# A change to a kernel

A Trainium2 kernel in Tile for eight cores. Each change is traced through the code before it is run; then its result is given, and at the end why.

## The inputs

From the reference program:

~~~python
D_MODEL = 1024
BATCH = 1
SEQ = 512
DEPTH = 1
NSA_HEADS = 8
NSA_KV_GROUPS = 2
NSA_REP = NSA_HEADS // NSA_KV_GROUPS
NSA_HEAD_DIM = 64
CMP_LEN = 32
CMP_STRIDE = 16
SLC_LEN = 64
SLC_TOPK = 8
WIN_LEN = 512
Q_BLK = 128
SEL_Q_BLK = 64
FORCE_SCORE = 1.0e4
NEG = -1.0e30
GDN_HEADS = 4
GDN_HEAD_DIM = 128
GDN_CONV = 4
GDN_CHUNK = 64
FFN_DIM = 2816
FFN_CONV = 3
DEEPNORM_ALPHA = (2.0 * DEPTH) ** 0.25
DEEPNORM_BETA = (8.0 * DEPTH) ** -0.25
LN_EPS = 1e-5
RMS_EPS = 1e-6
NSA_Q_W = NSA_HEADS * NSA_HEAD_DIM
NSA_KV_W = NSA_KV_GROUPS * NSA_HEAD_DIM
GDN_W = GDN_HEADS * GDN_HEAD_DIM
IN_WIDTHS = (NSA_Q_W, NSA_KV_W, NSA_KV_W, NSA_KV_W, NSA_KV_W, NSA_KV_W, NSA_KV_W,
             3 * NSA_HEADS, 3 * GDN_W, GDN_HEADS, GDN_HEADS, GDN_W, 2 * D_MODEL)
IN_WIDTH = sum(IN_WIDTHS)
kernel_name = "nsa_gdn_gated_hybrid_deepnorm"
~~~

The reference program's inputs, by name, type and shape, before any split over the cores:

~~~text
x: bfloat16 [1, 512, 1024]
w_in: bfloat16 [1, 1024, 5408]
nsa_cmp_pos: bfloat16 [1, 2, 32, 64]
nsa_cmp_w1: bfloat16 [1, 2, 2048, 64]
nsa_cmp_w2: bfloat16 [1, 2, 64, 64]
w_nsa_out: bfloat16 [1, 512, 1024]
gdn_conv_w: bfloat16 [1, 4, 1536]
gdn_a_log: bfloat16 [1, 4]
gdn_dt_bias: bfloat16 [1, 4]
gdn_norm_w: bfloat16 [1, 128]
w_gdn_out: bfloat16 [1, 512, 1024]
w_o: bfloat16 [1, 1024, 1024]
ln1_g: bfloat16 [1, 1024]
ln1_b: bfloat16 [1, 1024]
ffn_w_up: bfloat16 [1, 1024, 5632]
ffn_conv_w: bfloat16 [1, 3, 5632]
ffn_w_down: bfloat16 [1, 2816, 1024]
ln2_g: bfloat16 [1, 1024]
ln2_b: bfloat16 [1, 1024]
~~~

## The kernel

This version passes the check below. Parts that the changes do not touch are left out, as marked.

~~~python
import ml_dtypes
import numpy as np
import concourse.bass as bass
from concourse import mybir
BF = mybir.dt.bfloat16
F32 = mybir.dt.float32
AL = mybir.AluOpType
AF = mybir.ActivationFunctionType
AX = mybir.AxisListType.X
RG = [list(range(8))]
NEG = -1.0e30
ALPHA = 2.0 ** 0.25
LN_EPS = 1e-5
RMS_EPS = 1e-6
O_Q, O_CK, O_CV, O_SK, O_SV, O_WK, O_WV = 0, 512, 640, 768, 896, 1024, 1152
O_G, O_GQ, O_GK, O_GV, O_B, O_D, O_GG, O_M = 1280, 1304, 1816, 2328, 2840, 2844, 2848, 3360
from concourse.kernels.custom_comms.operand import get_peer_info
from concourse.libnrt import PhysicalAddress, logical_to_physical_core_id
def input_shard_spec():
    return {}
def _constants():
    i = np.arange(128)
# ... lines 23 to 37 left out
    mc = np.where(t[:, None] >= end[None, :], 0.0, NEG)
    cols.append(mc.reshape(4, 128, 31).transpose(1, 0, 2).reshape(128, 124))
    cols.append((p <= f) * 1.0)
    cols.append((p > f) * 1.0)
    cb = np.concatenate(cols, axis=1).astype(ml_dtypes.bfloat16)
    pair = ((p % 64) == (f % 64)) / 1024.0
    valid = (np.arange(4)[None, :] * 128 + i[:, None] >= 31) * 1.0
    cf = np.concatenate([(p <= f) * 1.0, (p > f) * 1.0, np.ones((128, 128)), pair, valid], axis=1)
    def krows(pos):
        lo = pos % 256
        return np.stack([lo, pos - lo, np.ones_like(pos), np.ones_like(pos)])
    ka = np.concatenate([krows(t), krows(end)], axis=1).astype(ml_dtypes.bfloat16)
    qa = []
    for h in range(8):
        s = 2.0 ** -(h + 1)
        qa.append(np.stack([np.full(512, s), np.full(512, s), -s * (t % 256), -s * (t - t % 256)]))
    qa = np.stack(qa).astype(ml_dtypes.bfloat16)
    return cb, cf.astype(np.float32), ka, qa
def kernel(tc, ins, outs):
    nc = tc.nc
    out = outs[0]
    V, S, G, T = nc.vector, nc.scalar, nc.gpsimd, nc.tensor
# ... lines 60 to 63 left out
    qa_d = nc.inline_tensor(qa_np, name="qad")
    pid = nc.partition_id()
    ds = bass.ds
    x = ins["x"][0]
    w_in = ins["w_in"][0].rearrange("(t p) d -> p t d", p=128)
    cnt = [0]
    with (
        tc.sbuf_pool(name="sb0", bufs=1) as sb0,
        tc.psum_pool(name="pp", bufs=8) as pp,
        nc.allow_non_contiguous_dma(reason="small strided parameter loads"),
    ):
        pool = [sb0]
        def st(shape, dt, name, bufs=None, tag=None):
            if tag:
                return pool[-1].tile(shape, dt, name=name, tag=tag, bufs=bufs)
            return pool[-1].tile(shape, dt, name=name)
        def ps(shape=(128, 512), dt=F32):
            cnt[0] += 1
            return pp.tile(list(shape), dt, name=f"ps{cnt[0]}", tag="ps")
        def ld(dst, src):
            return nc.sync.dma_start(out=dst, in_=src)
        def lg(dst, src):
            return nc.gpsimd.dma_start(out=dst, in_=src)
        def act_set(name):
            tc.keep_in_program_order(S.preload_act_table_set(name))
        def gated(inst, gate):
            tc.add_manual_dep(inst.ins if hasattr(inst, "ins") else inst, gate.ins.name if hasattr(gate, "ins") else gate.name,
                              mybir.DependencyInfo(mybir.DependencyClass.Sync, mybir.DependencyReason.DATA),
                              reason="hold until the gate has run")
        def after(inst, gate):
            tc.add_manual_dep(inst.ins, gate.ins.name if hasattr(gate, "ins") else gate.name,
                              mybir.DependencyInfo(mybir.DependencyClass.NoSync, mybir.DependencyReason.SCHED_ONLY),
                              reason="same engine, later")
            return inst
        def act_set_after(name, gate):
            gated(S.preload_act_table_set(name), gate)
        cb = st([128, cb_np.shape[1]], BF, "cb")
        wO1 = st([128, 8, 1024], BF, "wO1")
        wO = st([128, 8, 1024], BF, "wO")
        wU = st([128, 8, 704], BF, "wU")
        wD = st([128, 8, 3, 1024], BF, "wD")
        lnp = st([128, 4, 512], BF, "lnp")
        xres = st([128, 512], BF, "xres")
        cJ = st([128, 128], F32, "cJ")
        cvf = st([34, 128], BF, "cvf")
        df = st([128, 6, 128], BF, "df")
        cwf = st([128, 34], F32, "cwf")
        eps_ln = st([128, 1], F32, "eps_ln")
# ... lines 112 to 117 left out
        wzf = st([128, 512], F32, "wzf")
        xe = [st([128, 8, 128], BF, f"xe{c}") for c in range(4)]
        uR = [st([128, 8, 64], BF, f"ur{m}") for m in range(3)]
        y2 = [st([128, 256], BF, f"y2{q}") for q in range(2)]
        NM = (128, 128, 96)
        hhs = {}
        early = tc.sbuf_pool(name="sb1", bufs=1)
        pool.append(early.__enter__())
        xn = st([128, 4, 1024], BF, "xn")
        xr = x.rearrange("(t p) d -> p t d", p=128)
        ld(cb[:, 0:128], cb_d[:, 0:128])
        for t in range(4):
            ld(xn[:, t, :], xr[:, t, :])
        arm = pid // 4
        wA = st([128, 8, 128], BF, "wA")
        colA = nc.sync.snap((pid % 4) * 128 + arm * O_GK)
        for k in range(0, 8, 4):
            ld(wA[:, k:k + 4, :], w_in[:, k:k + 4, ds(colA, 128)])
        hd = nc.sync.snap(pid % 4)
        gcw = ins["gdn_conv_w"][0]
        cwb = st([128, 12], BF, "cwb")
        ld(cwb[:, 0:4], gcw[:, ds(512 + hd * 128, 128)].rearrange("k p -> p k"))
        wN5 = st([128, 8, 5], BF, "wN5")
        ld(wN5[:], w_in[:, :, ds(O_B + hd, 5)])
        cI, cOne, cMU, cML, cMN, cMT, cB32, cO64, cO128 = (cb[:, 128 * j:128 * (j + 1)] for j in range(9))
        cMC = cb[:, 1152:1276]
        cTri = cb[:, 1276:1404]
        cSL = cb[:, 1404:1532]
        V.memset(eps_ln[:], LN_EPS)
        V.memset(wz[:], 0.0)
        G.memset(wzf[:], 0.0)
        def warm(n, gate=None, cols=512):
            p = ps()
            for _ in range(n):
                w_ = T.matmul(p[:, 0:cols], lhsT=wz[:, 0:128], rhs=wz[:, 0:cols], start=True, stop=True)
                if gate is not None:
                    gated(w_, gate)
        warm(9)
        def fl(t):
            return t[:].rearrange("p n s -> p (n s)")
        xT = st([128, 8, 512], BF, "xT")
        def transpose_x():
            for k in range(8):
                p = ps((128, 512), BF)
                for t in range(4):
                    T.transpose(p[:, 128 * t:128 * t + 128], xn[:, t, 128 * k:128 * k + 128], cI)
                if k % 2 or k == 6:
                    last = V.tensor_copy(xT[:, k, :], p[:])
                else:
                    S.copy(xT[:, k, :], p[:])
            return last
        def projT(w, c0, m):
            p = ps()
            for k in range(8):
                T.matmul(p[0:m, :], lhsT=w[:, k, c0:c0 + m], rhs=xT[:, k, :], start=k == 0, stop=k == 7)
            return p
        fcw = ins["ffn_conv_w"][0]
        wo_v = ins["w_o"][0].rearrange("(t p) d -> p t d", p=128)
        wu_v = ins["ffn_w_up"][0].rearrange("(t p) d -> p t d", p=128)
        wd_v = ins["ffn_w_down"][0].rearrange("(r c) d -> c r d", c=352)
        def load_down(m, gate, rs=((0, 4), (4, 8))):
            n = 128 if m < 2 else 96
            for r, r2 in rs:
                d = ld(wD[0:n, r:r2, m, :], wd_v[128 * m:128 * m + n, r:r2, :])
                if gate is not None:
                    gated(d, gate)
        def load_lnp(j0, gate=None):
            for j in (j0, j0 + 1):
                for i in range(2):
                    d = ld(lnp[64 * i:64 * i + 64, j, :],
                           ins[("ln1_g", "ln1_b", "ln2_g", "ln2_b")[j]][0:1, 512 * i:512 * i + 512].to_broadcast([64, 512]))
                    if gate is not None:
                        gated(d, gate)
        def shared_loads():
            small = []
            for i in range(2):
                small.append((xres[64 * i:64 * i + 64, :], x[ds(pid * 64, 64), 512 * i:512 * i + 512]))
            small.append((cJ[:], cf_d[:, 384:512]))
            for j, nme in enumerate(("ln1_g", "ln1_b")):
                small.append((cvf[18 + 8 * j:26 + 8 * j, :], ins[nme][0].rearrange("(k p) -> k p", p=128)))
            for m in range(3):
                n = 128 if m < 2 else 96
                for b in range(2):
                    c = 6 * m + 3 * b
                    small.append((cvf[c:c + 3, 0:n], fcw[:, ds(2816 * b + pid * 352 + m * 128, n)]))
            big = []
            for i, nme in enumerate(("w_nsa_out", "w_gdn_out")):
                big.append((wO1[:, 4 * i:4 * i + 4, :], ins[nme][0].rearrange("(r p) d -> p r d", p=128)))
            for k in range(0, 8, 4):
                big.append((wO[:, k:k + 4, :], wo_v[:, k:k + 4, :]))
            for i in range(2):
                big.append((wU[:, :, 352 * i:352 * i + 352], wu_v[:, :, ds(2816 * i + pid * 352, 352)]))
            for j, (d_, s_) in enumerate(big):
                ld(d_, s_)
                if 0 < j:
                    for d2, s2 in small[4 * j - 4:4 * j]:
                        ld(d2, s2)
            load_lnp(0)
            load_down(0, None, ((0, 2),))
        V.memset(cvf[:], 0.0)
        def nsa_arm(cc):
            p4 = nc.sync.snap(pid % 4)
            p4g = nc.gpsimd.snap(pid % 4)
            grp = nc.sync.snap(p4 // 2)
            transpose_x()
            wS = st([128, 8, 128], BF, "wS")
            ld(wS[:, :, 0:64], w_in[:, :, ds(O_SK + grp * 64, 64)])
            ld(wS[:, :, 64:128], w_in[:, :, ds(O_WK + grp * 64, 64)])
            lg(cb[:, 128:512], cb_d[:, 128:512])
            wN = st([128, 8, 146], BF, "wN")
            ld(wN[:, :, 0:64], w_in[:, :, ds(O_SV + grp * 64, 64)])
            ld(wN[:, :, 64:128], w_in[:, :, ds(O_WV + grp * 64, 64)])
            ld(wN[:, :, 128:146], w_in[:, :, ds(O_G + p4 * 2, 18)])
            wB = st([128, 8, 128], BF, "wB")
            ld(wB[:, :, 0:64], w_in[:, :, ds(O_CK + grp * 64, 64)])
            ld(wB[:, :, 64:128], w_in[:, :, ds(O_CV + grp * 64, 64)])
            w1 = st([128, 32, 128], BF, "w1")
            V.memset(w1[0:64, :, 64:128], 0.0)
            V.memset(w1[64:128, :, 0:64], 0.0)
            for i in range(2):
                ld(w1[64 * i:64 * i + 64, :, 64 * i:64 * i + 64],
                   ins["nsa_cmp_w1"][0, i].rearrange("(l d) o -> d l o", d=64))
            wM = st([128, 8, 384], BF, "wM")
            ld(wM[:, :, 0:256], w_in[:, :, ds(O_M + p4 * 256, 256)])
            ld(wM[:, :, 256:384], w_in[:, :, ds(O_GG + p4 * 128, 128)])
            shared_loads()
            qTs = [st([68, 512], BF, f"qT{h}") for h in range(2)]
            ksT = st([68, 512], BF, "ksT")
            kwT = st([68, 512], BF, "kwT")
            kcT = st([68, 31], BF, "kcT")
            for h in range(2):
                lg(qTs[h][64:68, :], qa_d[ds(p4g * 2 + h, 1), :, :].rearrange("a b c -> (a b) c"))
            lg(ksT[64:68, :], ka_d[:, 0:512])
            lg(kwT[64:68, :], ka_d[:, 0:512])
            lg(kcT[64:68, :], ka_d[:, 512:543])
            lg(cb[:, 1152:1276], cb_d[:, 1152:1276])
            w2 = st([128, 64], BF, "w2")
            lg(w2[:], ins["nsa_cmp_w2"][0].rearrange("i d o -> (i d) o"))
            posn = st([32, 2, 64], BF, "posn")
            lg(posn[:], ins["nsa_cmp_pos"][0].rearrange("i l d -> l i d"))
# ... lines 258 to 271 left out
            OFF = {0: (0, 0), 1: (0, 128), 2: (1, 0), 3: (2, 0)}
            pn = {}
            def scores(h, b):
                sp = [ps((128, w)) for w in (384, 384, 512)]
                P = st([128, 1280], BF, f"P{h}{b}")
# ... lines 277 to 287 left out
            def norm(h, b):
                V.reciprocal(den[:, h, b, :], den[:, h, b, :])
                V.tensor_tensor(den[:, h, b, :], den[:, h, b, :], sgt[:, :, 8 * ((b + 1) % 3) + h], AL.mult)
                for q in range(4):
                    V.tensor_scalar(dgm[:, h, b, 128 * q:128 * q + 128], cI, den[:, h, b, q:q + 1], None, AL.mult)
            evd = [None]
            def flip(h, b):
# ... lines 295 to 301 left out
                e = st([128, 1280], BF, f"e{h}{b}")
                S.copy(e[:, 0:512], tp[0][:])
                evd[0] = V.tensor_copy(e[:, 512:1024], tp[1][:])
                S.copy(e[:, 1024:1280], tp[2][:])
                return [e[:, o_:o_ + w_] for o_, w_ in ((0, 512), (512, 384), (1024, 256), (896, 128))]
            def weigh(h, b, e, first, last=False):
                for k in (range(3, -1, -1) if last else range(4)):
                    w_ = T.matmul(otp[64 * h:64 * h + 64, 128 * k:512], lhsT=vex[:, k, b, :], rhs=e[k],
                                  start=first and k == 0, stop=last and k == 0)
                return w_
            def merge(c):
                p = projT(wM, 128 * c, 128)
                return S.activation(gT[:, :, c, :], p[:].rearrange("p (s t) -> p s t", s=8), AF.Tanh, scale=0.5)
            nwp = ps((128, 1), BF)
            T.transpose(nwp[:], nwr[:], cI[0:1, 0:1])
# ... lines 317 to 321 left out
            for t in range(4):
# ... lines 323 to 325 left out
                V.tensor_copy(vex[:, t, :, :], p[:, 0:128].rearrange("p (b d) -> p b d", b=2))
                S.copy(graw[:, t, :], p[:, 128:146])
            S.activation(graw[:], graw[:], AF.Tanh, scale=0.5)
            sgt = st([128, 4, 18], F32, "sgt")
# ... lines 330 to 339 left out
            kcv = st([128, 512], BF, "kcv")
            S.copy(kcv[:], p[:])
            kcw = st([128, 32, 31], BF, "kcw")
            for l in range(2):
# ... lines 344 to 378 left out
            for h in range(2):
                T.matmul(p[:, 124 * h:124 * h + 124], lhsT=cI, rhs=cMC, start=True, stop=False)
                for q in range(4):
                    o_ = 124 * h + 31 * q
                    T.matmul(p[:, o_:o_ + 31], lhsT=qTs[h][:, 128 * q:128 * q + 128], rhs=kcT[:], start=False, stop=q == 3)
            pv = p[:].rearrange("p (q n) -> p q n", n=31)
            nmc = st([128, 8], F32, "nmc")
# ... lines 386 to 398 left out
            weigh(1, 0, e, True)
            gated(cc.rebase(), pcx)
            gated(merge(1), pcx)
            p = projT(wM, 256, 128)
# ... lines 403 to 407 left out
            for h in range(2):
# ... lines 409 to 411 left out
                ec = st([31, 512], BF, f"ec{h}")
                S.copy(ec[:], p[:])
                Pc[h] = ec
            weigh(1, 1, e, False)
            for h in range(2):
                pvl = T.matmul(otp[64 * h:64 * h + 64, :], lhsT=vce[:], rhs=Pc[h][:], start=False, stop=True)
            warm(64, pvl, 64)
            S.copy(oT[:, :, :], otp[:].rearrange("p (s t) -> p s t", s=8))
        def gdn_arm(cc):
            hd = nc.sync.snap(pid % 4)
            hg_ = nc.gpsimd.snap(pid % 4)
            act_set("silu_and_others")
            xlast = transpose_x()
            wG = st([128, 8, 256], BF, "wG")
            wM = st([128, 8, 256], BF, "wM")
            for j, o in ((1, O_GQ), (2, O_GV)):
                ld(wG[:, :, 128 * j - 128:128 * j], w_in[:, :, ds(o + hd * 128, 128)])
            ld(wM[:], w_in[:, :, ds(O_M + 1024 + hd * 256, 256)])
            lg(cb[:, 128:], cb_d[:, 128:])
            al2 = st([128, 2], BF, "al2")
            lg(al2[:, 0:1], ins["gdn_a_log"][0:1, ds(hg_, 1)].to_broadcast([128, 1]))
            lg(al2[:, 1:2], ins["gdn_dt_bias"][0:1, ds(hg_, 1)].to_broadcast([128, 1]))
            for j, o in ((1, 0), (2, 1024)):
                lg(cwb[:, 4 * j:4 * j + 4], gcw[:, ds(o + hg_ * 128, 128)].rearrange("k p -> p k"))
            cf = st([128, 384], F32, "cf")
            lg(cf[:], cf_d[:, 0:384])
# ... lines 438 to 445 left out
            def diag_taps(j, eng):
                cwc = eng.tensor_copy(cw[:, 4 * j:4 * j + 4], cwb[:, 4 * j:4 * j + 4])
                if eng is V:
                    gated(cwc, xlast)
                for i in range(4 * j, 4 * j + 4):
                    eng.tensor_scalar(dg[:, i, :], cI, cw[:, i:i + 1], None, AL.mult)
# ... lines 452 to 455 left out
            def proj(j):
                p = ps()
                w, c0 = (wG, 128 * j - 128) if j else (wA, 0)
                for k in range(8):
                    T.matmul(p[:], lhsT=w[:, k, c0:c0 + 128], rhs=xT[:, k, :], start=k == 0, stop=k == 7)
                    if k == 8 - 3 * j:
                        yield
                if j == 2:
                    yield
                S.copy(hqs[j][:, 3:515], p[:])
                yield
            def conv(j):
                p2 = ps()
                for i in range(4):
                    T.matmul(p2[:], lhsT=dg[:, 4 * j + i, :], rhs=hqs[j][:, i:i + 512], start=i == 0, stop=i == 3)
                return p2
            for _ in proj(0):
                pass
# ... lines 474 to 483 left out
            S.activation(gth[:], graw[:, :, 0], AF.Tanh, scale=0.5)
            p = conv(0)
            pq = proj(1)
            next(pq)
# ... lines 488 to 528 left out
            def gate_steps(c, eng):
                p = ps()
                for k in range(8):
                    T.matmul(p[:], lhsT=wM[:, k, 128 * c:128 * c + 128], rhs=xT[:, k, :], start=k == 0, stop=k == 7)
                    if k % 2:
                        yield
                pv = p[:].rearrange("p (s t) -> p s t", s=8)
                if eng is S:
                    S.copy(gT[:, :, c, :], pv)
                else:
                    V.tensor_copy(gT[:, :, c, :], pv)
                yield
            for _ in pq:
                pass
            f0 = gate_steps(0, S)
            next(f0)
            next(f0)
            fg = gate_steps(1, S)
            dN = st([128, 4, 128], BF, "dN")
# ... lines 548 to 552 left out
            for n in range(4):
                c = slice(128 * n, 128 * n + 128)
                T.matmul(gpm[:, c], lhsT=gk[:, c], rhs=gk[:, c], start=True, stop=True)
            S.activation(fl(dN), p[:], AF.Exp)
            cqp = conv(1)
            pv_ = proj(2)
            next(pv_)
# ... lines 560 to 562 left out
            N = st([128, 4, 128], BF, "N")
# ... lines 564 to 572 left out
            def b4(m, n=4):
                return m.unsqueeze(1).to_broadcast([128, n, 128])
            grp = []
            for a in range(2):
                h = slice(2 * a, 2 * a + 2)
                P = st([128, 2, 128], BF, f"P{a}_0", 2, f"P{a}")
                V.tensor_tensor(P[:], N[:, h, :], b4(cB32, 2), AL.mult)
                PT = st([128, 2, 128], BF, f"PT{a}_0", 2, f"PT{a}")
                V.tensor_tensor(PT[:], ntp[:, 256 * a:256 * a + 256].rearrange("p (n s) -> p n s", n=2), b4(cB32, 2), AL.mult)
                Z = st([128, 2, 128], BF, f"Z{a}_0", 3, f"Z{a}")
                V.tensor_tensor(Z[:], PT[:], b4(cI, 2), AL.add)
                grp.append([P, PT, Z])
            No = []
            for j, m in enumerate((cO64, cO128)):
                o = st([128, 4, 128], BF, f"No{j}")
                G.tensor_tensor(o[:], N[:], b4(m), AL.mult)
                No.append(o)
            def mm2(p, a, b):
                for n in range(2):
                    T.matmul(p[:, 128 * n:128 * n + 128], lhsT=a[:, n, :], rhs=b[:, n, :], start=True, stop=True)
            def acc2(p, z, a, b):
                T.matmul(p[:, 0:256], lhsT=cI, rhs=fl(z), start=True, stop=False)
                for n in range(2):
                    T.matmul(p[:, 128 * n:128 * n + 128], lhsT=a[:, n, :], rhs=b[:, n, :], start=False, stop=n == 1)
            def cp(eng, o, i):
                if eng is S:
                    return S.copy(o, i)
                return V.tensor_copy(o, i)
            def sig_silu(e, p, nme):
                sg = st([128, 512], BF, "sg" + nme)
                S.activation(sg[:], e[:], AF.Exp, scale=-1.0)
                c = st([128, 512], BF, "c" + nme)
                V.tensor_tensor(c[:], p[:], sg[:], AL.mult)
                return c
            dl = st([128, 12], F32, "dl")
            ee = st([128, 12], F32, "ee")
# ... lines 609 to 614 left out
            def natural(src):
                p = ps((128, 512), BF)
                for n in range(4):
                    T.transpose(p[:, 128 * n:128 * n + 128], src[:, 128 * n:128 * n + 128], cI)
                return p
            for lev in range(4):
                nxt = []
                for a in range(2):
                    P, PT, Z = grp[a]
# ... lines 624 to 628 left out
                    if lev < 3:
                        p2 = ps((128, 256))
                        mm2(p2, P, PT)
                        PT2 = st([128, 2, 128], BF, f"PT{a}_{lev + 1}", 2, f"PT{a}")
                        cp(S, fl(PT2), p2[:])
                    nxt.append((P2, PT2))
                if lev == 0:
                    next(pv_)
                if lev == 1:
                    cvp = conv(2)
                if lev == 2:
                    sgq = st([128, 512], BF, "sgq")
# ... lines 641 to 645 left out
                    for n in range(4):
                        for i in range(2):
                            T.matmul(pd[:, 128 * n:128 * n + 128], lhsT=slh[:, i, n, :], rhs=cTri, start=False, stop=n == 3 and i == 1)
                if lev == 3:
                    next(fg)
                    next(fg)
                for a in range(2):
                    Z = grp[a][2]
# ... lines 654 to 656 left out
                    Z2 = st([128, 2, 128], BF, f"Z{a}_{lev + 1}", 3, f"Z{a}")
                    zcp = cp(S if a == 0 else V, fl(Z2), p3[:])
                    grp[a] = [P2, PT2, Z2]
                if lev == 0:
# ... lines 661 to 689 left out
            def merge_head(j):
                mid = []
                for a in range(2):
                    Z = zs[a]
# ... lines 694 to 696 left out
                    X = st([128, 2, 128], BF, f"X{a}_{j}")
                    xc = cp(V, fl(X), p1[:])
                    p2 = ps((128, 256), BF)
                    for n in range(2):
                        T.transpose(p2[:, 128 * n:128 * n + 128], Z[:, n, :], cI)
                    Tn = st([128, 2, 128], BF, f"T{a}_{j}")
                    cp(S, fl(Tn), p2[:])
                    mid.append((X, Tn))
                return mid, xc
            def merge_tail(j, mid):
                for a in range(2):
                    X, Tn = mid[a]
                    p3 = ps((128, 256))
                    acc2(p3, zs[a], Tn, X)
                    Z2 = st([128, 2, 128], BF, f"Zm{a}_{j}", 3, f"Z{a}")
                    zc = cp(S if a == 0 else V, fl(Z2), p3[:])
                    zs[a] = Z2
                return zc
            mid, xc = merge_head(0)
            S.activation(fl(dT), pd[:], AF.Exp)
            gated(V.tensor_tensor(cvv[:], cvp[:], ev[:], AL.mult), xc)
            apm = ps()
            for n in range(4):
                c = slice(128 * n, 128 * n + 128)
                T.matmul(apm[:, c], lhsT=gk[:, c], rhs=cq[:, c], start=True, stop=True)
            next(f0)
            AT = st([128, 4, 128], BF, "AT")
            apc = st([128, 512], BF, "apc")
# ... lines 725 to 728 left out
            pnv = natural(cvv)
            S.copy(apc[:], apm[:])
            G.tensor_tensor(fl(AT), apc[:], fl(dT), AL.mult)
            mid, xc = merge_head(1)
            for n in range(4):
                gated(V.tensor_scalar(bvk[:, n, 0:128], pnv[:, 128 * n:128 * n + 128], beta[:, n:n + 1], None, AL.mult), xc)
            p = natural(cq)
            next(f0)
            merge_tail(1, mid)
            S.copy(fl(qn), p[:])
            next(fg)
            for _ in f0:
                pass
            u = st([128, 4, 128], BF, "u")
            wneg = st([128, 4, 128], BF, "wneg")
            pw, pu = ps(), ps()
            def uw(p, n, o):
                T.matmul(p[:, 128 * n:128 * n + 128], lhsT=zs[n // 2][:, n % 2, :], rhs=bvk[:, n, o:o + 128], start=True, stop=True)
            for n in range(1, 4):
                uw(pw, n, 128)
            for n in range(4):
                uw(pu, n, 0)
            S.activation(wneg[:, 1:4, :].rearrange("p n s -> p (n s)"), pw[:, 128:512], AF.Copy, scale=-1.0)
            V.tensor_copy(u[:, 0, :], pu[:, 0:128])
            S.copy(u[:, 1:4, :].rearrange("p n s -> p (n s)"), pu[:, 128:512])
            next(fg)
            BT = st([128, 3, 128], BF, "BT")
# ... lines 756 to 761 left out
            for n in range(1, 3):
                c = slice(128 * (n - 1), 128 * n)
                T.matmul(p[:, c], lhsT=cI, rhs=del_[:, n - 1, :], start=True, stop=False)
                T.matmul(p[:, c], lhsT=wneg[:, n, :], rhs=kd[:, n, :], start=False, stop=True)
            V.tensor_copy(fl(PTn), p[:])
            p = ps((128, 384))
            for n in range(1, 4):
                c = slice(128 * (n - 1), 128 * n)
                T.matmul(p[:, c], lhsT=qn[:, n, :], rhs=deg[:, n, :], start=True, stop=False)
                T.matmul(p[:, c], lhsT=wneg[:, n, :], rhs=AT[:, n, :], start=False, stop=True)
            S.copy(fl(BT), p[:])
            for _ in fg:
                pass
# ... lines 775 to 780 left out
            def outp(n):
                op = opt[n // 2][:, 128 * (n % 2):128 * (n % 2) + 128]
                T.matmul(op, lhsT=u[:, n, :], rhs=AT[:, n, :], start=True, stop=n == 0)
                if n > 0:
                    T.matmul(op, lhsT=Ss[n - 1][:], rhs=BT[:, n - 1, :], start=False, stop=True)
            def rms_sq(a):
                S.activation(osq[a][:], opt[a][:], AF.Square)
                T.matmul(sps[a][:], lhsT=cOne, rhs=sqq[:, 256 * a:256 * a + 256], start=True, stop=False)
                T.matmul(sps[a][:], lhsT=cOne, rhs=osq[a][:], start=False, stop=True)
            def rms_ln(a):
                S.activation(rst[a][:], sps[a][:], AF.Ln, scale=1.0 / 128, bias=qsc[:, 0:1])
            def rms_out(a):
                S.activation(rst[a][:], rst[a][:], AF.Exp, scale=-0.5)
                V.tensor_tensor(oT[:, 4 * a:4 * a + 4, :], opt[a][:].rearrange("p (s t) -> p s t", s=4),
                                rst[a][:].rearrange("p (s t) -> p s t", s=4), AL.mult)
# ... lines 796 to 798 left out
            outp(1)
            gated(cc.rebase(), lateg[0])
            T.matmul(pS[2][:], lhsT=PTn[:, 1, :], rhs=Ss[1][:], start=False, stop=True)
            V.tensor_copy(Ss[2][:], pS[2][:])
            outp(2)
            outp(3)
            rms_sq(0)
            rms_sq(1)
            rms_ln(0)
            rms_ln(1)
            rms_out(0)
            rms_out(1)
            act_set("exp_and_others")
            warm(2)
            p = ps()
            for _ in range(2):
                T.matmul(p[:], lhsT=wzf[:, 0:128], rhs=wzf[:], start=True, stop=True)
        def layer_norm(prod, scale, resid, gi, o, tag):
            r = [st([128, 256], F32, f"r{tag}{q}") for q in range(2)]
            sq = st([128, 256], BF, f"sq{tag}")
            sm = st([128, 2, 2], F32, f"sm{tag}")
            p = ps((128, 2))
            for q in range(2):
                h = slice(256 * q, 256 * q + 256)
                V.scalar_tensor_tensor(r[q][:], in0=prod[q][:], scalar=scale, in1=resid[:, h], op0=AL.mult, op1=AL.add,
                                       accum_out=sm[:, q, 0:1])
                S.activation(sq[:], r[q][:], AF.Square, accum_out=sm[:, q, 1:2])
                jm = T.matmul(p[:], lhsT=cJ, rhs=sm[:, q, :], start=q == 0, stop=q == 1)
            if tag == "a":
                warm(5, jm)
            vv = st([128, 1], F32, f"vv{tag}")
            V.tensor_scalar(vv[:], p[:, 0:1], p[:, 0:1], p[:, 1:2], AL.mult, AL.subtract)
            rr = st([128, 1], F32, f"rr{tag}")
            S.activation(rr[:], vv[:], AF.Ln, scale=-1.0, bias=eps_ln[:, 0:1])
            S.activation(rr[:], rr[:], AF.Exp, scale=-0.5)
            if tag == "a":
                for q in range(2):
                    V.tensor_scalar(o[q][:], r[q][:], p[:, 0:1], rr[:, 0:1], AL.subtract, AL.mult)
                return
            t1 = [st([128, 256], F32, f"t1{tag}{q}") for q in range(2)]
            for q in range(2):
                h = slice(256 * q, 256 * q + 256)
                V.scalar_tensor_tensor(t1[q][:], in0=r[q][:], scalar=p[:, 0:1], in1=lnp[:, gi, h], op0=AL.subtract, op1=AL.mult)
            for q in range(2):
                h = slice(256 * q, 256 * q + 256)
                V.scalar_tensor_tensor(o[q][:], in0=t1[q][:], scalar=rr[:, 0:1], in1=lnp[:, gi + 1, h], op0=AL.mult, op1=AL.add)
        def up_half(m, b, c, p):
            n = NM[m]
            for h in range(2):
                umm = T.matmul(p[0:n, :].rearrange("p (r t) -> p r t", r=8),
                               lhsT=wU[:, 4 * h + c, 352 * b + 128 * m:352 * b + 128 * m + n],
                               rhs=xe[c][:, :, 64 * h:64 * h + 64], start=c == 0 and h == 0, stop=c == 3 and h == 1)
            return umm
        def up_out(m, b, p):
            n = NM[m]
            if True:
                hhs[m, b] = st([128, 514], BF, f"hh{m}{b}")
            hh = hhs[m, b]
            V.memset(hh[:, 0:2], 0.0)
            S.copy(hh[0:n, 2:514], p[0:n, :])
        def conv(m, b):
            n = NM[m]
            hh = hhs[m, b]
            if m == 2:
                p2 = ps()
                for i in range(3):
                    T.matmul(p2[0:n, :], lhsT=df[0:n, 3 * b + i, 0:n], rhs=hh[0:n, i:i + 512], start=i == 0, stop=i == 2)
                return p2
            a = st([128, 512], BF, f"ca{m}{b}")
            c = 6 * m + 3 * b
            V.tensor_scalar(a[:], hh[:, 0:512], cwf[:, c:c + 1], None, AL.mult)
            V.scalar_tensor_tensor(a[:], in0=hh[:, 1:513], scalar=cwf[:, c + 1:c + 2], in1=a[:], op0=AL.mult, op1=AL.add)
            V.scalar_tensor_tensor(a[:], in0=hh[:, 2:514], scalar=cwf[:, c + 2:c + 3], in1=a[:], op0=AL.mult, op1=AL.add)
            return a
        def glu(m, cc):
            n = NM[m]
            g_, v_ = conv(m, 0), conv(m, 1)
            sg = st([128, 512], BF, f"sg{m}")
            S.activation(sg[0:n, :], g_[0:n, :], AF.Silu)
            uu = st([128, 8, 64], BF, f"uu{m}")
            V.tensor_tensor(uu[0:n].rearrange("p s t -> p (s t)"), v_[0:n, :], sg[0:n, :], AL.mult)
            inc = cc.remote_dma_broadcast_einops(uR[m][0:n], uu[0:n], remote_sem=cc.sems[6 + m], rearrange="R p S f -> S p R f")
            cc.wait_inc(cc.sems[6 + m], inc, acquire=[uR[m][0:n]])
        def down(m, q, fps):
            n = 128 if m < 2 else 96
            for r in range(8):
                for i in range(2):
                    T.matmul(fps[q][64 * i:64 * i + 64, :], lhsT=uR[m][0:n, r, :],
                             rhs=wD[0:n, r, m, 512 * i + 256 * q:512 * i + 256 * q + 256],
                             start=(m == 0 and r == 0), stop=(m == 2 and r == 7))
        def middle(cc):
            r0, r1_ = cc.sems[0:2]
            inc2 = cc.remote_dma_broadcast_einops(gR[:], gT[:], remote_sem=r1_, rearrange="R p S b f -> S p R b f")
            inc = cc.remote_dma_broadcast_einops(oR[:], oT[:], remote_sem=r0, rearrange="R p S f -> S p R f")
            held = G.memset(gate_[:], 0.0)
            after(held, cc.last_trigger)
            ax = st([128, 512], F32, "ax")
            axg = G.tensor_scalar(ax[:], xres[:], ALPHA, None, AL.mult)
            after(axg, held)
            load_down(0, held, ((2, 4), (4, 8)))
            load_down(1, held, ((0, 4),))
            cc.wait_inc(r0, inc, acquire=[oR[:]])
            cc.wait_inc(r1_, inc2, acquire=[gR[:]])
            cwp = ps((128, 34), BF)
            T.transpose(cwp[:], cvf[:], cI[0:34, 0:34])
            V.tensor_copy(cwf[:], cwp[:])
            for j in range(12, 18):
                gated(G.tensor_scalar(df[:, j - 12, :], cI, cwf[:, j:j + 1], None, AL.mult), axg)
            lna = st([128, 2, 512], F32, "lna")
            G.tensor_scalar(lna[:], lnp[:, 0:2, :], ALPHA, None, AL.mult)
            og = st([128, 4, 64], BF, "og")
            V.tensor_tensor(og[:], oR[:, 4:8, :], gR[:, 0:4, 2, :], AL.mult)
            tg = st([128, 4, 2, 64], BF, "tg")
            S.activation(tg[:], gR[:, 4:8, 0:2, :], AF.Tanh, scale=0.5)
            mxs = [ps((128, 256)) for _ in range(2)]
            ym = {}
            for c0 in (0, 4):
                for b in range(2):
                    y = ps((128, 256))
                    for c in range(4):
                        for r in range(4):
                            ymm = T.matmul(y[:, 64 * c:64 * c + 64], lhsT=wO1[:, 4 * b + r, 128 * (c0 + c):128 * (c0 + c) + 128],
                                           rhs=og[:, r, :] if b else oR[:, r, :], start=r == 0, stop=r == 3)
                    if b == 0 and c0 == 0:
                        act_set_after("natural_log_exp_and_others", ymm)
                    m_ = st([128, 4, 64], BF, f"m{b}{c0}")
                    mv_ = m_[:].rearrange("p (r c) t -> p r c t", c=2)
                    yv_ = y[:].rearrange("p (r c t) -> p r c t", r=2, c=2)
                    r0_ = c0 // 2
                    gsrc = tg[:, r0_:r0_ + 2, :, :] if b else gR[:, r0_:r0_ + 2, 0:2, :]
                    V.scalar_tensor_tensor(mv_, in0=gsrc, scalar=1.0, in1=yv_, op0=AL.add, op1=AL.mult)
                    ym[b, c0] = m_
            mTs = []
            for c0 in (0, 4):
                mT = st([128, 4, 64], BF, f"mT{c0}")
                V.tensor_tensor(mT[:], ym[0, c0][:], ym[1, c0][:], AL.add)
                mTs.append(mT)
            for c4, q in ((0, 0), (0, 1), (4, 0), (4, 1)):
                for c in range(c4, c4 + 4):
                    for i in range(2):
                        womm = T.matmul(mxs[q][64 * i:64 * i + 64, :], lhsT=mTs[c // 4][:, c % 4, :],
                                        rhs=wO[:, c, 512 * i + 256 * q:512 * i + 256 * q + 256], start=c == 0, stop=c == 7)
            warm(4, womm)
            x1 = [st([128, 256], BF, f"x1{q}") for q in range(2)]
            layer_norm(mxs, 0.5, ax, 0, x1, "a")
            x1T = []
            for c in range(4):
                p = ps((128, 128), BF)
                xtt = T.transpose(p[:], x1[c // 2][:, 128 * (c % 2):128 * (c % 2) + 128], cI)
                o = st([128, 128], BF, f"x1T{c}")
                for i in range(2):
                    k, h = 18 + 4 * i + c, slice(64 * i, 64 * i + 64)
                    if c % 2:
                        S.activation(o[:, h], p[:, h], AF.Identity, scale=cwf[:, k:k + 1], bias=cwf[:, k + 8:k + 9])
                    else:
                        V.tensor_scalar(o[:, h], p[:, h], cwf[:, k:k + 1], cwf[:, k + 8:k + 9], AL.mult, AL.add)
                x1T.append(o)
            warm(5, xtt)
            act_set("silu_and_others")
            for c in range(4):
                inc = cc.remote_dma_broadcast_einops(xe[c][:], x1T[c][:], remote_sem=cc.sems[2 + c], repeat="R p f -> S p R f")
            sent = cc.last_trigger
            for c in range(4):
                cc.wait_inc(cc.sems[2 + c], inc, acquire=[xe[c][:]])
            pu = [ps(), ps()]
            for c in range(4):
                for b in range(2):
                    umm = up_half(0, b, c, pu[b])
                    if c == b == 0:
                        gmm = umm
            load_down(1, gmm, ((4, 8),))
            load_down(2, gmm)
            load_lnp(2, gmm)
            for b in range(2):
                up_out(0, b, pu[b])
            ax1 = st([128, 512], F32, "ax1")
            for q in range(2):
                h = slice(256 * q, 256 * q + 256)
                after(G.tensor_tensor(ax1[:, h], x1[q][:], lna[:, 0, h], AL.mult), sent)
                G.tensor_tensor(ax1[:, h], ax1[:, h], lna[:, 1, h], AL.add)
            glu(0, cc)
            for m in (1, 2):
                pu = [ps(), ps()]
                for b in range(2):
                    for c in range(4):
                        up_half(m, b, c, pu[b])
                    up_out(m, b, pu[b])
                glu(m, cc)
            fps = [ps((128, 256)) for _ in range(2)]
            for m, q in ((0, 0), (0, 1), (1, 0), (1, 1), (2, 0), (2, 1)):
                down(m, q, fps)
            act_set("natural_log_exp_and_others")
            layer_norm(fps, 1.0, ax1, 2, y2, "b")
            for h in range(2):
                S.dma_start(out=out[0, 0:64, 512 * h:512 * h + 256], in_=y2[0][64 * h:64 * h + 64, :])
        with tc.collective(replica_groups=RG, shared_outs=[t_[:] for t_ in (oR, gR, *xe, *uR)], sems=9) as cc:
            with tc.If(pid > 3) as cmp:
                with tc.sbuf_pool(name="arm1", bufs=1) as a:
                    pool.append(a)
                    with tc.manual_schedule(engines={mybir.EngineType.PE, mybir.EngineType.Activation}):
                        gdn_arm(cc)
                    pool.pop()
                with tc.sbuf_pool(name="mid1", bufs=1, reuse_waits="tile") as a:
                    pool.append(a)
                    middle(cc)
                    pool.pop()
            with cmp.Else():
                with tc.sbuf_pool(name="arm0", bufs=1) as a:
                    pool.append(a)
                    nsa_arm(cc)
                    pool.pop()
                with tc.sbuf_pool(name="mid0", bufs=1, reuse_waits="tile") as a:
                    pool.append(a)
                    middle(cc)
                    pool.pop()
        early.__exit__(None, None, None)
        pool.pop()
        late = tc.sbuf_pool(name="sb2", bufs=1, reuse_waits="tile")
        pool.append(late.__enter__())
        fin = [st([128, 8, 256], BF, f"fin{c}") for c in range(2)]
        for c in range(2):
            G.memset(fin[c][:], 0.0)
        pieces = [(0, 0, 64), (0, 64, 128), (1, 0, 64), (1, 64, 128)]
        with tc.collective(replica_groups=RG, shared_outs=[fin[0][:], fin[1][:]], sems=len(pieces)) as cc:
            for arm in tc.SwitchCoreId([mybir.EngineType.Pool], n=256):
                rank = arm.logical % 8
                chip = [PhysicalAddress.from_phys(logical_to_physical_core_id(arm.logical - rank + r, arm.node_id_4), node_id=arm.node_id_4) for r in range(8)]
                to = get_peer_info(arm.pa, chip[0])
                for k, (c, p0, p1) in enumerate(pieces):
                    if rank:
                        cc.remote_dma(fin[c][p0:p1, rank, :], y2[c][p0:p1, :], remote_sem=cc.sems[k], pid=to.peer_pid,
                                      routing_id=to.peer_routing_id, dma_engine_mask=to.peer_dma_mask)
                if rank == 0:
                    cc.wait_entry_barrier(synchronizes=[fin[0][:], fin[1][:]])
                    inc = sum(get_peer_info(a, chip[0]).peer_dma_mask.bit_count() for a in chip[1:])
                    for k, (c, p0, p1) in enumerate(pieces):
                        cc.wait_inc(cc.sems[k], inc, acquire=[fin[c][p0:p1]])
        for c, p0, p1 in pieces:
            h, t0, t1 = p0 // 64, p0 % 64, (p1 - 1) % 64 + 1
            last = ld(out[0, 64:512, 512 * h + 256 * c:512 * h + 256 * c + 256].rearrange("(r t) f -> t r f", t=64)[t0:t1], fin[c][p0:p1, 1:8, :])
        for h in range(2):
            after(ld(out[0, 0:64, 512 * h + 256:512 * h + 512], y2[1][64 * h:64 * h + 64, :]), last)
        late.__exit__(None, None, None)
~~~

## The check

Each version is built for the chip and then run in the instruction-level simulator with its race detector on. The run must end, and the outputs must be finite and agree with the reference within bounds. A version can fail by a data race, a semaphore race, a deadlock, NaN or inf, wrong values, a read of memory that it has not written, or a refusal by the build. The simulator fills memory that was never written with NaN and refuses most reads of bytes that still belong to an earlier tile. Tile gives a tile its slot at its first write; tiles of one tag take their slots in the order in which the code first writes them, while other ready work may be reordered; a deadlock over slots is found when the kernel is built.

## Change 1, to the kernel above

~~~diff
--- before.py
+++ after.py
@@ -195,11 +195,15 @@
             small.append((cJ[:], cf_d[:, 384:512]))
             for j, nme in enumerate(("ln1_g", "ln1_b")):
                 small.append((cvf[18 + 8 * j:26 + 8 * j, :], ins[nme][0].rearrange("(k p) -> k p", p=128)))
-            for m in range(3):
-                n = 128 if m < 2 else 96
+            for m in range(2):
                 for b in range(2):
                     c = 6 * m + 3 * b
-                    small.append((cvf[c:c + 3, 0:n], fcw[:, ds(2816 * b + pid * 352 + m * 128, n)]))
+                    small.append((cvf[c:c + 3, :], fcw[:, ds(2816 * b + pid * 352 + m * 128, 128)]))
+            for b in range(2):
+                small.append((cvf[12:15, 64 * b:64 * b + 64], fcw[:, ds(2816 * b + pid * 352 + 256, 64)]))
+                for i in range(2):
+                    o_ = 64 * i + 32 * b
+                    small.append((cvf[15:18, o_:o_ + 32], fcw[:, ds(2816 * b + pid * 352 + 320, 32)]))
             big = []
             for i, nme in enumerate(("w_nsa_out", "w_gdn_out")):
                 big.append((wO1[:, 4 * i:4 * i + 4, :], ins[nme][0].rearrange("(r p) d -> p r d", p=128)))
@@ -857,22 +861,51 @@
             V.memset(hh[:, 0:2], 0.0)
             S.copy(hh[0:n, 2:514], p[0:n, :])
         def conv(m, b):
-            n = NM[m]
             hh = hhs[m, b]
-            if m == 2:
-                p2 = ps()
-                for i in range(3):
-                    T.matmul(p2[0:n, :], lhsT=df[0:n, 3 * b + i, 0:n], rhs=hh[0:n, i:i + 512], start=i == 0, stop=i == 2)
-                return p2
             a = st([128, 512], BF, f"ca{m}{b}")
             c = 6 * m + 3 * b
             V.tensor_scalar(a[:], hh[:, 0:512], cwf[:, c:c + 1], None, AL.mult)
             V.scalar_tensor_tensor(a[:], in0=hh[:, 1:513], scalar=cwf[:, c + 1:c + 2], in1=a[:], op0=AL.mult, op1=AL.add)
             V.scalar_tensor_tensor(a[:], in0=hh[:, 2:514], scalar=cwf[:, c + 2:c + 3], in1=a[:], op0=AL.mult, op1=AL.add)
             return a
-        def glu(m, cc):
+        def up_last(wX):
+            pa, pb = ps(), ps((128, 258))
+            for c in range(4):
+                for h in range(2):
+                    T.matmul(pa[:].rearrange("p (r t) -> p r t", r=8), lhsT=wX[:, 4 * h + c, 0:128],
+                             rhs=xe[c][:, :, 64 * h:64 * h + 64], start=c == 0 and h == 0, stop=c == 3 and h == 1)
+            ha = st([128, 514], BF, "ha")
+            V.memset(ha[:, 0:2], 0.0)
+            S.copy(ha[:, 2:514], pa[:])
+            for c in range(4):
+                for h in range(2):
+                    T.matmul(pb[64:128, 0:2], lhsT=wX[:, 4 * h + c, 128:192], rhs=xe[c][:, 3, 64 * h + 62:64 * h + 64],
+                             start=c == 0 and h == 0, stop=c == 3 and h == 1)
+            for c in range(4):
+                for h in range(2):
+                    f = dict(start=c == 0 and h == 0, stop=c == 3 and h == 1)
+                    for i in range(2):
+                        T.matmul(pb[64 * i:64 * i + 64, 2:258].rearrange("p (r t) -> p r t", r=4), lhsT=wX[:, 4 * h + c, 128:192],
+                                 rhs=xe[c][:, 4 * i:4 * i + 4, 64 * h:64 * h + 64], **f)
+            hb = st([128, 258], BF, "hb")
+            V.memset(hb[0:64, 0:2], 0.0)
+            S.copy(hb[:, 2:258], pb[:, 2:258])
+            V.tensor_copy(hb[64:128, 0:2], pb[64:128, 0:2])
+            outs_ = []
+            for b in range(2):
+                p2 = ps()
+                for i in range(3):
+                    f = dict(start=i == 0, stop=i == 2)
+                    k = slice(64 * b, 64 * b + 64)
+                    T.matmul(p2[0:64, :], lhsT=df[k, i, k], rhs=ha[k, i:i + 512], **f)
+                    for j in range(2):
+                        k = slice(64 * j + 32 * b, 64 * j + 32 * b + 32)
+                        T.matmul(p2[64:96, 256 * j:256 * j + 256], lhsT=df[k, 3 + i, k], rhs=hb[k, i:i + 256], **f)
+                outs_.append(p2)
+            return outs_
+        def glu(m, cc, wX=None):
             n = NM[m]
-            g_, v_ = conv(m, 0), conv(m, 1)
+            g_, v_ = (conv(m, 0), conv(m, 1)) if m < 2 else up_last(wX)
             sg = st([128, 512], BF, f"sg{m}")
             S.activation(sg[0:n, :], g_[0:n, :], AF.Silu)
             uu = st([128, 8, 64], BF, f"uu{m}")
@@ -972,18 +1005,22 @@
             for b in range(2):
                 up_out(0, b, pu[b])
             ax1 = st([128, 512], F32, "ax1")
+            wX = st([128, 8, 192], BF, "wX")
+            for b in range(2):
+                for o_, f0, n in ((64 * b, 256, 64), (128 + 32 * b, 320, 32)):
+                    after(G.tensor_copy(wX[:, :, o_:o_ + n], wU[:, :, 352 * b + f0:352 * b + f0 + n]), sent)
             for q in range(2):
                 h = slice(256 * q, 256 * q + 256)
                 after(G.tensor_tensor(ax1[:, h], x1[q][:], lna[:, 0, h], AL.mult), sent)
                 G.tensor_tensor(ax1[:, h], ax1[:, h], lna[:, 1, h], AL.add)
             glu(0, cc)
-            for m in (1, 2):
-                pu = [ps(), ps()]
-                for b in range(2):
-                    for c in range(4):
-                        up_half(m, b, c, pu[b])
-                    up_out(m, b, pu[b])
-                glu(m, cc)
+            pu = [ps(), ps()]
+            for b in range(2):
+                for c in range(4):
+                    up_half(1, b, c, pu[b])
+                up_out(1, b, pu[b])
+            glu(1, cc)
+            glu(2, cc, wX)
             fps = [ps((128, 256)) for _ in range(2)]
             for m, q in ((0, 0), (0, 1), (1, 0), (1, 1), (2, 0), (2, 1)):
                 down(m, q, fps)
~~~

### Trace

1. Hunks in order.
 - `shared_loads`: the filter taps of the last FFN block go into `cvf` rows 12 to 17 in a new column layout. The count of `small` changes.
 - `conv`, `up_last`, `glu`: the m=2 branch goes. `up_last` brings PSUM tiles `pa`, `pb` and two `p2` (tag `ps`, 8 buffers) and SBUF tiles `ha`, `hb`. It reads `wX`, `xe` and `df`.
 - `middle`: new tile `wX` [128, 8, 192], filled by four GpSimd copies from `wU`. The m loop becomes m=1 alone, followed by `glu(2, cc, wX)`.

2. Are all of `small` issued? Entries are 2 (`xres`) + 1 (`cJ`) + 2 (ln1) + 4 (m=0,1) + 2·(1+2) = 15. `big` has 2 + 2 + 2 = 6 entries, so `small[4 * j - 4:4 * j]` for j=1..5 covers indices 0 to 19. All 15 are issued.

3. Tap layout. Rows 12:15 get columns 0:64 (b=0, channels 256..319) and 64:128 (b=1). Rows 15:18 get `o_ = 64 * i + 32 * b`: 0, 32, 64, 96, each 32 wide, with channels 320..351. No column is missed, and `V.memset(cvf[:], 0.0)` stands before the arms.
 After the transpose, `cwf[:, 12+i]` holds tap i by partition. `df[:, j - 12, :]` for j=12..17 gives slots 0..2 for the 64-channel part and 3..5 for the 32-channel part. `df[k, i, k]` and `df[k, 3 + i, k]` therefore pick the right diagonals.

4. `wX`. The copies write columns 0:64, 64:128, 128:160 and 160:192 from `352 * b + 256` and `352 * b + 320`. Every column is written under that name before `up_last`, and `wU` is loaded by `shared_loads`. Both operands are SBUF, so GpSimd may take them. `after(..., sent)` names `cc.last_trigger`, as the neighbouring `ax1` lines do. The tile costs 3072 bytes per partition. The two m=2 `hh` tiles (1028 each) go, while `ha` (1028) and `hb` (516) come. The growth is about 2.5 KiB, and the total cannot be formed.

5. `up_last`, first part. `pa` is 512 columns of fp32, one bank; `start` holds only at c=0, h=0 and `stop` at c=3, h=1. That is one group of eight matmuls over one column range. `ha` has its two leading zeros from `V.memset` and 512 copied columns, so `ha[k, i:i + 512]` reads at most column 513. This closes.

6. `pb`: can its groups clear each other? The first group writes `pb[64:128, 0:2]` from `xe[c][:, 3, 64 * h + 62:64 * h + 64]`, tokens 254 and 255. It ends before the second loop starts. The second loop has two groups open at once, i=0 on partitions 0..63 and i=1 on 64..127. These lie in different quadrants, so their `start` clears are separate.
 The `start` of i=1 clears the bits of columns 0:2 in quadrants 2 and 3, but the Trainium skill's PSUM page says only bits are cleared, not data, and no later matmul touches those columns. `V.tensor_copy(hb[64:128, 0:2], pb[64:128, 0:2])` reads valid sums. Here `pb` is sound.

7. `hb` indices. Partitions 0..63 hold tokens 0..255 after two zeros. Partitions 64..127 hold tokens 256..511 after tokens 254 and 255. `hb[k, i:i + 256]` ends at column 257 of 258. The halo is right.

8. The filter matmuls: is each of their groups safe in `p2`? Written out for b=0:
 - i=0: `p2[0:64, :]`, lhsT partitions 0..63, start.
 - i=0, j=0: `p2[64:96, 0:256]`, lhsT partitions 0..31, start.
 - i=0, j=1: `p2[64:96, 256:512]`, lhsT partitions 64..95, start.
 - i=1: the same three without start.
 - i=2: the same three, with stop.
 The `p2[0:64]` group sits in quadrants 0 and 1, alone, and is sound. The j=0 and j=1 groups are on disjoint columns of the same 2 KiB bank, both in quadrant 2 (partitions 64..95), and both open at once.

9. Following the written-bits in quadrant 2. After i=0, j=0 the bits of columns 0:256 are set and the data is tap 0. Then i=0, j=1 comes with `start=True`: the PSUM page gives the zero region as the whole bank times the quadrants written, so the bits of columns 0:256 are cleared, and the bits of 256:512 set.
 At i=1, j=0 has no start and finds its bits clear, so it overwrites tap 0 with tap 1 and sets the bits. At i=2, j=0 adds tap 2. Columns 0:256 end with taps 1 and 2 only; j=1 keeps all three. PE order makes this the same on every schedule. The line is `f = dict(start=i == 0, stop=i == 2)` shared by both j.

10. Is the lost tap seen downstream? b=0 loses it for the gate and b=1 for the value. So channels 320..351 of each core, tokens 0..255, have `silu(g)*v` from two taps instead of three. These go through `uu`, `uR[2]` and `down(2, q, fps)` to every output column of half the tokens. 32 of 352 hidden channels are wrong there. Values stay finite: the overwrite stores a real product. The check's bounds are not shown, so an effect diluted by the residual might slip under them, but that is a narrow way out.

11. A second fault in the same lines. For b=0 the j=0 and j=1 matmuls use row tiles 0 and 64 (b=1: 32 and 96), with K=32, M=32, and write one bank and one quadrant back to back. The PSUM page says two TensorE writes from different row tiles of one tiling mode into one bank and quadrant collide, and that software must keep them apart. Both instructions are on the PE queue, with no wait between them. If the race detector models row tiles, it would stop the run before any comparison. Whether it does is not shown by the printed lines.

12. Remaining places. PSUM slots: `pa`, `pb` and two `p2` reach at most four of eight buffers beside earlier tiles whose readers are already coded. The reads of `g_[0:96]` and `v_[0:96]` touch only partitions 0..95, all written by 64 + 32 rows. `V.tensor_tensor` has one PSUM tensor input. The remote send for m=2 still uses `cc.sems[8]` with its own `wait_inc`, and no wait was lost with the removed block.

13. Weighing. The loss of tap 0 in columns 0:256 follows from the written-bits on every schedule. The row-tile collision is possible and would be met earlier if detected, so a bank conflict is the second candidate. Forecast: the run ends with finite outputs that disagree with the reference on half the tokens.

Verdict before the run: it gives wrong values (chance of passing: 7 in 100).

### Result

The version failed with a data race.

~~~text
concourse.bass_interp.WorkerRaceCondition: Worker process crashed during simulation: 1 (exit code 1), 2 (exit code 1), 3 (exit code 1), 4 (exit code 1), 5 (exit code 1), 6 (exit code 1), 7 (exit code 1), 8 (exit code 1)
Worker 1 raised bass_rust.PsumBankConflict: PSUM bank conflict (core 0): PE WRITE(ps178_2256) and the earlier PE WRITE(ps178_2256) both use PSUM bank 3, partitions 64-95, and nothing orders them: the earlier instruction is PE instruction #1024 and engine PE is only synchronized with PE instructions through #1018. PSUM collision: two Tensor Engine matmuls from different row tiles (stationary operands at SBUF partitions 0 and 64, tiling mode 32x32) write the same PSUM bank quadrant (partitions 64-95 and 64-95) without ordering. The PE array runs different row tiles of one tiling mode concurrentl [cut]
Prior Instruction I-2258 :  PE Matmult wait:S[Activation_88]>=71 out=[dt.float32@ps178_2256_set+32768:[[512, 32], [1, 256]]] in=[dt.bfloat16@hb_2252_set:[[258, 32], [1, 256]], dt.bfloat16@df_116_set+384:[[768, 32], [1, 32]]] start_tensor_calc=True stop_tensor_calc=False tile_size=(32, 32) tile_position=(0, 64) ldweights=False  layer=timed_kernel
Current Instruction I-2259 :  PE Matmult wait:S[DVE_88]>=126 out=[dt.float32@ps178_2256_set+33024:[[512, 32], [1, 256]]] in=[dt.bfloat16@hb_2252_set+16512:[[258, 32], [1, 256]], dt.bfloat16@df_116_set+49600:[[768, 32], [1, 32]]] start_tensor_calc=True stop_tensor_calc=False tile_size=(32, 32) tile_position=(64, 64) ldweights=False  layer=timed_kernel
Prior Instruction Traceback:
File "kernel.py", line 1049, in kernel
middle(cc)
File "kernel.py", line 1023, in middle
glu(2, cc, wX)
File "kernel.py", line 908, in glu
g_, v_ = (conv(m, 0), conv(m, 1)) if m < 2 else up_last(wX)
~~~

## Trying a fix

Step 11 found this: `ps178` is `p2` for b=0, and I-2258 and I-2259 are its j=0 and j=1 matmuls at i=0, row tiles 0 and 64 on partitions 64-95. One row tile is needed; the same lines also need step 9's clear mended.

~~~diff
--- before.py
+++ after.py
@@ -896,10 +896,11 @@
                 p2 = ps()
                 for i in range(3):
-                    f = dict(start=i == 0, stop=i == 2)
                     k = slice(64 * b, 64 * b + 64)
-                    T.matmul(p2[0:64, :], lhsT=df[k, i, k], rhs=ha[k, i:i + 512], **f)
-                    for j in range(2):
-                        k = slice(64 * j + 32 * b, 64 * j + 32 * b + 32)
-                        T.matmul(p2[64:96, 256 * j:256 * j + 256], lhsT=df[k, 3 + i, k], rhs=hb[k, i:i + 256], **f)
+                    T.matmul(p2[0:64, :], lhsT=df[k, i, k], rhs=ha[k, i:i + 512], start=i == 0, stop=i == 2)
+                for j in range(2):
+                    k = slice(64 * j + 32 * b, 64 * j + 32 * b + 32)
+                    for i in range(3):
+                        T.matmul(p2[64:96, 256 * j:256 * j + 256], lhsT=df[:, 3 + i, k], rhs=hb[:, i:i + 256],
+                                 start=i == 0, stop=i == 2)
                 outs_.append(p2)
             return outs_
~~~

Both halves now contract over all 128 partitions, so they share one row span; the off-diagonal zeros of `df` drop the other channels, and `hb` is fully written and finite. With j outermost, the second `start` clears only bits of a finished sum. PSUM and SBUF totals do not change. The remaining risk is the 64-row group beside the 128-row ones in one bank, but its quadrants are different, and the message tests the quadrant. Chance of passing: 88 in 100.

The patched version passed the check.

The pass confirms that the patched version has no detected conflict and agrees with the reference within the bounds; it was not run on a chip. The patch cures both faults and adds no wait. It gives up running the two 32-row tiles side by side, while the compact layout of the change stays. Row span and loop order were changed together, so no run tested either alone.

## Why change 1 failed

The rule that decides the case is on the Trainium skill's PSUM page: queue order does not separate two TensorE writes from different row tiles of one tiling mode into one bank and quadrant. Before the change, the m=2 branch of `conv` was safe: its three matmuls per `p2` all took rows 0 to 95 and formed one accumulation group.

A chip would be harmed too: the page measured error 1004 for such writes at four or more fp32 columns, and here there are 256.

The trace in hindsight. Step 11 had the right pair and rule, yet called its detection unsettled: "Whether it does is not shown by the printed lines." Step 13 then ranked the written-bits loss first because it was certain. But the race detector is on during the simulation, while outputs are compared after the run ends. Steps 8 and 11 already held the operands: different start partitions, 32 rows each, `p2[64:96]` for both j, and nothing that makes the second wait for the first. Step 11's "with no wait between them" is not exact: the message shows that I-2259 carries a wait on a DVE semaphore, but that wait does not say that the earlier matmul has finished. That was enough to rank the conflict higher, since a detected one stops the run before any comparison.

The finding of steps 8 and 9, that `start` at j=1 clears j=0's bits and loses tap 0, agrees with the PSUM page. The failing run stopped before any comparison, so no run showed the wrong values.

To carry over. When a change splits a matmul's contraction into slices at different start partitions, check whether two slices of one tiling mode write the same PSUM bank and quadrant; disjoint columns and PE queue order do not make that safe. Then check separately whether one group's `start` clears another group still open there.
